# A change to a kernel

A Trainium2 kernel in raw Bass. Each change is traced through the code before it is run; then its result is given, and at the end why.

## The inputs

From the reference program:

~~~python
D_MODEL = 1024
BATCH = 1
SEQ = 1024
DEPTH = 1
DEC_BATCH = 8
DEC_SEQ = 4
PAST_LEN = 2048
PAGE_SIZE = 128
DH = 64
NSA_H = 8
NSA_KVH = 2
NSA_R = NSA_H // NSA_KVH
CMP_L = 32
CMP_S = 16
CMP_HID = 128
SEL_L = 64
SEL_N = 16
WIN = 512
SSD_H = 8
SSD_P = 64
SSD_INNER = SSD_H * SSD_P
SSD_G = 2
SSD_N = 64
SSD_CONV = 4
SSD_CONV_DIM = SSD_INNER + 2 * SSD_G * SSD_N
SSD_CHUNK = 128
DIL_PAIRS = ((128, 1), (512, 4), (2048, 16))
DIL_HG = 4
DIL_H = DIL_HG * len(DIL_PAIRS)
MEM_LEN = 256
MEM_H = 4
MEM_DH = 64
D_FF = 2816
FFN_CONV = 3
Q_BLOCK = 128
EPS = 1e-6
NEG = -1.0e30
FORCE_BONUS = 1.0e4
IN_SIZES = (NSA_H * DH, 6 * NSA_KVH * DH, 3 * NSA_H, SSD_INNER, SSD_CONV_DIM, SSD_H, 3 * DIL_H * DH, 3 * D_MODEL)
IN_COLS = sum(IN_SIZES)
kernel_name = 'hybrid_nsa_ssd_dilated_decoder_step'
~~~

The reference program's inputs, by name, type and shape:

~~~text
x_prompt: float32 [1, 1024, 1024]
x_sample: float32 [8, 4, 1024]
cache_nsa_kv: float32 [1, 160, 128, 4, 2, 64]
cache_nsa_win: float32 [1, 8, 512, 2, 2, 64]
state_ssm: float32 [1, 8, 8, 64, 64]
state_ssd_conv: float32 [1, 8, 3, 768]
cache_dil_w128: float32 [1, 8, 128, 2, 4, 64]
cache_dil_w512: float32 [1, 8, 512, 2, 4, 64]
cache_dil_w2048: float32 [1, 8, 2048, 2, 4, 64]
cache_mem_kv: float32 [1, 8, 256, 2, 4, 64]
state_ffn_conv: float32 [1, 8, 2, 5632]
page_table: int32 [8, 16]
mem_prompt: float32 [1, 256, 1024]
norm_g: float32 [1, 6, 1024]
w_in: float32 [1, 1024, 7968]
nsa_pe: float32 [1, 2, 32, 64]
nsa_cmp_w1: float32 [1, 2, 2048, 128]
nsa_cmp_w2: float32 [1, 2, 128, 64]
ssd_conv_w: float32 [1, 4, 768]
ssd_conv_b: float32 [1, 768]
ssd_dt_bias: float32 [1, 8]
ssd_a_log: float32 [1, 8]
ssd_d: float32 [1, 8]
ssd_norm_g: float32 [1, 512]
w_br_a: float32 [1, 512, 1024]
w_br_b: float32 [1, 512, 1024]
w_br_c: float32 [1, 256, 1024]
w_out: float32 [1, 1024, 1024]
mem_norm_g: float32 [1, 1024]
w_mq: float32 [1, 1024, 256]
w_mkv: float32 [1, 1024, 512]
w_mo: float32 [1, 256, 1024]
ffn_w_up: float32 [1, 1024, 5632]
ffn_conv_w: float32 [1, 3, 5632]
ffn_conv_b: float32 [1, 5632]
ffn_w_down: float32 [1, 2816, 1024]
~~~

## The kernel

This version passes the check below. Parts that the changes do not touch are left out, as marked.

~~~python
from contextlib import ExitStack
import numpy as np
import concourse.bass as bass
from concourse import mybir
F32 = mybir.dt.float32
I32 = mybir.dt.int32
ALU = mybir.AluOpType
ACT = mybir.ActivationFunctionType
AX = mybir.AxisListType
P = 128
D = 1024
DK = D // P
SEQ = 1024
PT = SEQ // P
DB, DT = 8, 4
NS = DB * DT
TOK = SEQ + NS
TILES = [(t * P, P) for t in range(PT)] + [(SEQ, NS)]
PAST = 2048
# ... lines 20 to 22 left out
NSA_H, KVH, NSA_R = 8, 2, 4
CMP_L, CMP_S, HID = 32, 16, 128
SEL_L, SEL_N = 64, 16
WIN = 512
SH, SP, SG, SN = 8, 64, 2, 64
# ... lines 28 to 31 left out
DG = 4
DILH = DG * len(DIL)
MEM = 256
# ... lines 35 to 40 left out
NCMP_P = (SEQ - CMP_L) // CMP_S + 1
NSEL = -(-(PAST + DT) // SEL_L)
C_Q = 0
# ... lines 44 to 67 left out
    def ps(self, name, shape):
        return self.stack.enter_context(self.nc.psum_tensor(f"{self.name}_{name}", shape, F32))
# ... lines 70 to 81 left out
class Lane:
    def __init__(self, steps, pe=None, act=None, dve=None, pool=None, sp=None):
        self.steps = steps
        self.pe, self.act, self.dve, self.pool, self.sp = pe, act, dve, pool, sp
def together(nc, *plan):
    order = sorted((start + (k + 0.5) * length / lane.steps, i)
                   for i, (lane, start, length) in enumerate(plan) for k in range(lane.steps))
    def turns(eng, programs, early=False):
        own = [program(eng) if program else iter(()) for program in programs]
        if early:
            for program in own:
                next(program, None)
        for _, i in order:
            next(own[i], None)
        done = object()
        while own:
            own = [program for program in own if next(program, done) is not done]
    with nc.Block() as block:
        @block.tensor
        def _(pe):
            turns(pe, [lane.pe for lane, _, _ in plan])
        @block.scalar
        def _(act):
            turns(act, [lane.act for lane, _, _ in plan])
        @block.vector
        def _(dve):
            turns(dve, [lane.dve for lane, _, _ in plan])
        @block.gpsimd
        def _(pool):
            clear(nc, pool)
            turns(pool, [lane.pool for lane, _, _ in plan], True)
        @block.sync
        def _(sp):
            turns(sp, [lane.sp for lane, _, _ in plan], True)
class Dense:
    RING = 4
    def __init__(self, nc, st, u_T, ins, proj, graw, parts):
        self.u_T, self.proj, self.graw, self.parts = u_T, proj, graw, parts
        self.third = TOK // 3
        self.w = st.sb("w", [P, 2, max(DK * (n if kind == "proj" else 2 * P) for kind, _, n in parts)])
        self.ob = st.sb("ob", [P, self.RING, max(n if kind == "proj" else self.third for kind, _, n in parts)])
        self.ps = [st.ps(f"ps{i}", [P, 512]) for i in range(2)]
        self.w_in = [st.sem("w0_in"), st.sem("w1_in")]
        self.product = st.sem("product")
        self.copied = [st.sem("copied_even"), st.sem("copied_odd")]
# ... lines 127 to 129 left out
        own = [[(i, j) for j in range(9 if kind == "proj" else 6)] for i, (kind, _, _) in enumerate(parts)]
# ... lines 131 to 137 left out
        for i, (kind, _, _) in enumerate(parts):
# ... lines 139 to 141 left out
    def view(self, i):
        kind, _, n = self.parts[i]
        if kind == "proj":
            return self.w[:, i % 2, 0:DK * n].rearrange("p (k n) -> p k n", n=n)
        return self.w[:, i % 2, 0:DK * 2 * P].rearrange("p (k b n) -> p k b n", b=2, n=P)
    def chunk(self, u):
        i, j = self.units[u]
        kind, _, n = self.parts[i]
# ... lines 150 to 152 left out
        kind, _, n = self.parts[i]
# ... lines 154 to 160 left out
    def load(self, sp, i):
        kind, a, n = self.parts[i]
        if kind == "proj":
            sp.dma_start(self.view(i), self.w_k[:, :, a:a + n]).then_inc(self.w_in[i % 2], 16)
        else:
            for x in range(2):
                m, b = divmod(a + x, 3)
                sp.dma_start(self.view(i)[:, :, x, :], self.w_gate[:, :, b, m * P:(m + 1) * P]).then_inc(self.w_in[i % 2], 16)
    def store(self, sp, u):
        i, j = self.units[u]
        kind, a, n = self.parts[i]
        rows, cols = self.shape(u)
        sp.wait_ge(self.copied[u % 2], u // 2 + 1)
        if self.chunk(u):
            wide_ones = 4 if n % 4 == 0 else 3
            out = self.proj[SEQ:TOK, a:a + wide_ones * cols].rearrange("t (c j) -> c t j", j=cols)
            sp.dma_start(out, self.ob[0:wide_ones * NS, u % self.RING, 0:cols]).then_inc(self.stored[u % self.RING], 16)
            if n % 4:
                sp.dma_start(self.proj[SEQ:TOK, a + 3 * cols:a + n],
                             self.ob[3 * NS:P, u % self.RING, 0:n - 3 * cols]).then_inc(self.stored[u % self.RING], 16)
        elif kind == "proj":
            r0 = TILES[j][0]
            sp.dma_start(self.proj[r0:r0 + rows, a:a + n], self.ob[0:rows, u % self.RING, 0:n]).then_inc(self.stored[u % self.RING], 16)
        else:
            x, c = divmod(j, 3)
            m, b = divmod(a + x, 3)
            sp.dma_start(self.graw[b, m * P:(m + 1) * P, c * self.third:(c + 1) * self.third],
                         self.ob[:, u % self.RING, 0:self.third]).then_inc(self.stored[u % self.RING], 16)
# ... lines 189 to 198 stand in the diff
                kind, a, n = parts[i]
                rows, cols = self.shape(u)
                if j == 0:
# ... lines 202 to 230 stand in the diff
                    eng.wait_ge(self.product, u + 1)
                    if u >= ring:
# ... lines 233 to 241 stand in the diff
        def dve_program(dve):
            return copy_out(dve, dve.tensor_copy, [side for side in range(2) if side not in on_act])
        def sp_program(sp):
# ... lines 245 to 247 left out
            elif not follows:
                self.written(sp, lo)
            yield
            for u in range(lo, hi):
                for i in range(2, len(parts)):
                    if u in self.loaded_from[i]:
                        sp.wait_ge(self.product, self.over[i - 2])
# ... lines 255 to 268 stand in the diff
    tiles = [(r0, m, x_rows(t), u_T, 0) for t, (r0, m) in enumerate(TILES)]
    n, own = len(tiles), len(tiles) + MEM // P
    xt = st.sb("x", [P, RING, D])
# ... lines 272 to 276 left out
    w = st.sb("w", [P, DK, cols])
    rows = junk[:, :].rearrange("p (t c) -> p t c", c=cols)
    ps = st.ps("ps", [P, 4, P])
# ... lines 280 to 285 left out
    def pe_tiles(pe, ts):
        for t in ts:
            m = tiles[t][1]
            for j in range(2):
                pe.wait_ge(scaled, 2 * t + 2)
                if t or j:
                    pe.wait_ge(copied, 2 * t + j)
# ... lines 293 to 304 left out
    def pe_memory(pe):
        yield from pe_tiles(pe, second)
        pe.wait_ge(w_in, 16)
        pe.wait_ge(copied, 2 * own)
# ... lines 309 to 353 left out
    def dve_tiles(dve, ts):
        for t in ts:
            r0, m, _, out_T, g = tiles[t]
            if t + 1 < own:
                scale(dve, t + 1)
            for j in range(2):
                dve.wait_ge(turned, 2 * t + j + 1)
                dve.tensor_tensor(out_T[:, 4 * j:4 * j + 4, r0:r0 + m], ps[:, :, 0:m],
                                  wide(gcol[:, g, 4 * j:4 * j + 4], m), ALU.mult).then_inc(copied, 1)
# ... lines 363 to 369 left out
    def dve_memory(dve):
        yield from dve_tiles(dve, second)
        for t in range(MEM // P):
# ... lines 373 to 375 left out
            dve.tensor_copy(rows[:, t, :], ps[:, :, :].rearrange("p a b -> p (a b)")[:, 0:cols]).then_inc(kv_copied, 1)
# ... lines 377 to 432 left out
def copies_lane(moves, moved):
    def act_program(act):
        for target, source in moves:
# ... lines 436 to 442 stand in the diff
    CW, CX = SEQ, SEQ + WIN + P
    WP = CX + NCMP_P + 1
    raw = st.sb("raw", [P, 4, 4, P])
    q_T = st.sb("q_T", [P, NSA_R, SEQ])
# ... lines 447 to 449 left out
    vcs = st.sb("vcs", [NCMP_P, P])
# ... lines 451 to 454 left out
    probs = st.sb("probs", [P, 3, KVH, WP])
    probs_T = st.sb("probs_T", [P, 4, 4, P])
    tops = st.sb("tops", [P, 3, KVH, 6])
    neg = st.sb("neg", [P, 3, KVH, 3])
# ... lines 459 to 467 stand in the diff
    topped, shifted, exped, inverted, weighted = (st.sem(x) for x in ("topped", "shifted", "exped", "inverted", "weighted"))
    turned, pv, out_made = st.sem("turned"), st.sem("pv"), st.sem("out_made")
    copied = [st.sem("copied_act"), st.sem("copied_dve")]
# ... lines 471 to 475 left out
    def units(i):
# ... lines 477 to 484 left out
        for part in sorted(sel + win + [("cmp", 0, n_cmp(i), TX + 8 * (PT - 1 - i), CX, 4)], key=lambda x: x[1] - x[2]):
            m = part[2] - part[1]
            for unit in out:
                col, last = unit[-1]
                at = col + last[2] - last[1]
# ... lines 490 to 492 left out
            else:
                out.append([(0, part)])
        return out
    def width_of(i, br):
        return (n_cmp(i), (i + 1) * P, min(i + 1, WIN // P + 1) * P)[br]
# ... lines 498 to 502 left out
        both = sel + win
# ... lines 504 to 506 left out
        unit0.append(unit0[-1] + len(units(i)))
        group0.append(group0[-1] + len(blocks(i)))
    def n_units(s):
# ... lines 510 to 525 stand in the diff
    raw_count = [sum(16 * (1 if preps[x][0] == "k" else KVH) for x in range(p % 4, p + 1, 4)) for p in range(len(preps))]
    def pe_program(pe):
        def turn(group, parts):
            if group >= 2:
                pe.wait_ge(copied[group % 2], group // 2)
            for at, src in enumerate(parts):
                mm = pe.transpose(T[group % 2][0:src.shape[1], at, :], src, ident[:, :])
            mm.then_inc(turned, 1)
        def score(s, j):
# ... lines 535 to 548 stand in the diff
            if j == 0:
                pe.wait_ge(weighted, 6 * (s + 1))
            group = group0[s] + j
            turn(group, [probs[:, s % 3, g, c:c + m] for c, m, _, _ in blocks(steps[s][1])[j] for g in range(KVH)])
# ... lines 553 to 565 stand in the diff
        for p in range(len(preps)):
            pe.wait_ge(raw_in[p % 4], raw_count[p])
            turn(p, [raw[:, p % 4, t, :] for t in range(4)])
            yield
        for side in range(2):
            pe.wait_ge(copied[side], len(preps) // 2)
        pe.wait_ge(kv_in, 16 * 4)
        for s in range(2):
# ... lines 574 to 592 stand in the diff
        if group % 2 == 0:
            eng.copy(out, src).then_inc(copied[0], 1)
        else:
            eng.tensor_copy(out, src).then_inc(copied[1], 1)
    def copy_preps(eng, side):
        for group, (_, _, _, out) in enumerate(preps):
# ... lines 599 to 601 left out
    def copy_probs(eng, s, j, side):
        group = group0[s] + j
        if group % 2 == side:
            pairs = blocks(steps[s][1])[j]
            m, w = pairs[0][1], 2 * len(pairs)
            if group >= group0[0] + 4:
# ... lines 608 to 617 stand in the diff
        act.wait_ge(gate_in, 16)
        act.activation(eg[:, :, :], eg[:, :, :], ACT.Exp, scale=-1.0).then_inc(gate_exped, 1)
        yield from copy_preps(act, 0)
        for br in range(3):
            exp(0, br)
        yield
        yield
# ... lines 625 to 643 stand in the diff
            r, i = steps[s]
            u = unit0[s] + j
            if i == 0 and j == 0:
                dve.wait_ge(tables, 2 * (r + 1))
            if j == 0 and s >= 3:
                dve.wait_ge(turned, group0[s - 2])
            parts = units(i)[j]
# ... lines 651 to 657 stand in the diff
        def shift(s):
            i = steps[s][1]
            t = tops[:, s % 3, :, :]
            for g in range(KVH):
                dve.wait_ge(biased[g], unit0[s + 1])
            if i >= 4:
                dve.tensor_tensor(t[:, :, 0:4:2], t[:, :, 0:4:2], t[:, :, 1:4:2], ALU.max).then_inc(topped, 1)
                dve.wait_ge(topped, sum(x >= 4 for _, x in steps[0:s + 1]))
            dve.tensor_scalar(neg[:, s % 3, :, 1:3], t[:, :, 0:4:2], -1.0e20, -(DH ** -0.5), ALU.max, ALU.mult)
            dve.tensor_scalar(neg[:, s % 3, :, 0:1], t[:, :, 4:5], -1.0e20, -(DH ** -0.5), ALU.max, ALU.mult).then_inc(shifted, 1)
        def weight(s):
            r, i = steps[s]
            dve.wait_ge(exped, 6 * (s + 1))
            gate = eg[:, i, :].rearrange("p (g x) -> p g x", g=KVH)[:, :, 3 * r:3 * r + 3]
            dve.scalar_tensor_tensor(rs[:, s % 3], sums[:, s % 3], 1.0e-30, gate, ALU.max, ALU.mult).then_inc(inverted, 1)
            dve.wait_ge(inverted, 2 * s + 1)
            dve.reciprocal(rs[:, s % 3], rs[:, s % 3]).then_inc(inverted, 1)
            dve.wait_ge(inverted, 2 * s + 2)
            for br in range(3):
                for g in range(KVH):
                    x = probs[:, s % 3, g, first_col[br]:first_col[br] + width_of(i, br)]
                    dve.tensor_scalar(x, x, rs[:, s % 3, g, br:br + 1], None, ALU.mult).then_inc(weighted, 1)
# ... lines 680 to 683 left out
        for s in range(2):
            for j in range(n_units(s)):
                bias(s, j)
            shift(s)
            if s == 0:
# ... lines 689 to 704 stand in the diff
                h = g * NSA_R + r
                pool.tensor_scalar(scaled[:, r % 2, g, :], tab[:, :], slopes[:, h:h + 1], None, ALU.mult).then_inc(tables, 1)
        pool.wait_ge(tab_in, 32)
# ... lines 708 to 710 left out
        for _ in range(len(preps) + 2):
            yield
        for s in range(n):
            r, i = steps[s]
            if i == 0 and 1 <= r < NSA_R - 1:
# ... lines 716 to 722 stand in the diff
    def sp_program(sp):
        def load_raw(p):
            kind, x, a, _ = preps[p]
# ... lines 726 to 739 left out
        sp.dma_start(kc[:, :], kc_T[DB, :, 0:NCMP_P]).then_inc(kv_in, 16)
        sp.dma_start(vcs[:, :], vc[DB, 0:NCMP_P, :]).then_inc(kv_in, 16)
        yield
        for p in range(len(preps)):
            if 1 <= p and p + 3 < len(preps):
# ... lines 745 to 747 left out
        yield
        for s in range(n):
            r, i = steps[s]
# ... lines 751 to 762 stand in the diff
    TW = 3 * P
    raw = st.sb("raw", [P, 2, PT, P])
    q_T = st.sb("q_T", [P, 2, SEQ])
# ... lines 766 to 770 left out
    probs = st.sb("probs", [P, 4, 2, 2 * P])
# ... lines 772 to 775 left out
    S = [st.ps(f"S{h}", [P, 2, 2 * P]) for h in range(2)]
    T = [st.ps(f"T{i}", [P, 4, P]) for i in range(2)]
    O = st.ps("O", [P, 2, P])
    raw_in, v_in, tab_in = st.sem("raw_in"), [st.sem("v0_in"), st.sem("v1_in")], st.sem("tab_in")
    scores, biased = st.sem("scores"), [st.sem("biased0"), st.sem("biased1")]
    shifted, exped, turned, pv, out_made = (st.sem(x) for x in ("shifted", "exped", "turned", "pv", "out_made"))
    copied = [st.sem("copied_act"), st.sem("copied_dve")]
# ... lines 783 to 813 left out
    preps = [(which, a) for which in range(2) for a in range(0, PT, 4)]
# ... lines 815 to 818 left out
    pairs = [(s, s + 1) for s in range(0, n_steps, 2)]
# ... lines 820 to 827 left out
    def pe_program(pe):
        def turn(group, parts):
            if group >= 2:
                pe.wait_ge(copied[group % 2], group // 2)
# ... lines 832 to 839 left out
        def score(s):
            n, t = divmod(s, PT)
            if t == 0:
                for x in range(NP - 2, NP):
                    group = prep_group[n, x]
                    pe.wait_ge(copied[group % 2], group // 2 + 1)
            keys = key_tiles(s)
            for h in range(2):
                d = slice(h * DH, (h + 1) * DH)
                if s >= 2:
                    pe.wait_ge(biased[h], s - s % 2)
# ... lines 851 to 853 left out
        def turn_probs(s):
            pe.wait_ge(exped, 2 * (s + 1))
            turn(turn_group[s], [probs[:, s % 4, h, e * P:(e + 1) * P] for e in range(len(key_tiles(s))) for h in range(2)])
        def values(s):
            n, t = divmod(s, PT)
            group, keys = turn_group[s], key_tiles(s)
            if t == 0:
                pe.wait_ge(v_in[n % 2], v_total[n])
            pe.wait_ge(copied[group % 2], group // 2 + 1)
            if s >= 2:
                pe.wait_ge(out_made, s - s % 2)
            for e, tile in enumerate(keys):
                for h in range(2):
                    d = slice(h * DH, (h + 1) * DH)
                    mm = pe.matmul(O[d, s % 2, :], v[:, n % 2, tile, d], probs_T[:, s % 4, 2 * e + h, :],
                                   start=(e == 0), stop=(e == len(keys) - 1))
            mm.then_inc(pv, 1)
# ... lines 871 to 894 left out
    def copy_group(eng, group, out_, src):
        eng.wait_ge(turned, group + 1)
        if group % 2 == 0:
            eng.copy(out_, src).then_inc(copied[0], 1)
        else:
            eng.tensor_copy(out_, src).then_inc(copied[1], 1)
# ... lines 901 to 905 left out
    def copy_probs(eng, s, side):
        group, w = turn_group[s], 2 * len(key_tiles(s))
        if group % 2 == side:
            if s >= 4:
                eng.wait_ge(pv, s - 3)
            copy_group(eng, group, probs_T[:, s % 4, 0:w, :], T[side][:, 0:w, :])
    def act_program(act):
        def exp(s):
            n, t = divmod(s, PT)
            act.wait_ge(shifted, s // 2 + 1)
            for h in range(2):
                x = probs[:, s % 4, h, 0:len(key_tiles(s)) * P]
                act.activation(x, x, ACT.Exp, scale=DH ** -0.5, bias=stat[:, n % 2, t, h:h + 1],
                               accum_out=stat[:, n % 2, t, 2 + h:3 + h]).then_inc(exped, 1)
# ... lines 920 to 937 left out
    def dve_program(dve):
        def bias(s):
            n, t = divmod(s, PT)
            if t == 0:
                dve.wait_ge(tables, 2 * (n + 1))
                if n >= 2:
                    dve.wait_ge(stored, stored_total[n - 2])
            if s >= 4:
                dve.wait_ge(turned, turn_group[s - 4] + 1)
            dve.wait_ge(scores, s - s % 2 + 2)
            keys = len(key_tiles(s))
            cols = slice(0, 2 * P) if keys == 2 else slice(2 * P, TW)
            for h in range(2):
                dve.tensor_tensor_reduce(probs[:, s % 4, h, 0:keys * P], S[h][:, s % 2, 0:keys * P],
                                         scaled[:, 2 * (n % 2) + h, cols], 1.0, -3.0e38, ALU.add, ALU.max,
                                         tops[:, s % 2, h:h + 1]).then_inc(biased[h], 1)
        def shift(a, b):
            n, t = divmod(a, PT)
            for h in range(2):
                dve.wait_ge(biased[h], b + 1)
            dve.tensor_scalar(stat[:, n % 2, t:t + 2, 0:2], tops[:, :, :], -1.0e20, -(DH ** -0.5), ALU.max, ALU.mult).then_inc(shifted, 1)
# ... lines 959 to 961 left out
        def take_out(s):
            n, t = divmod(s, PT)
            dve.wait_ge(pv, s - s % 2 + 2)
            dve.tensor_copy(in_tokens(n, t), tile_like(n, O[:, s % 2, :])).then_inc(out_made, 1)
# ... lines 966 to 988 left out
    def pool_program(pool):
# ... lines 990 to 998 left out
        for _ in range(NP + 1):
            yield
        for a, _ in pairs:
# ... lines 1002 to 1008 left out
    def sp_program(sp):
# ... lines 1010 to 1032 left out
        for _ in range(NP + 1):
            yield
        for s, _ in pairs:
# ... lines 1036 to 1054 left out
def compress_lane(nc, st, ins, proj, kc_T, vc, ident, written):
    assert (NCMP + 1) * CMP_S <= PAST and CMP_L == 2 * CMP_S
    LP = CMP_S // 2
    cols = 2 * KVH * DH
    per_page = PAGE // CMP_S
    rows = st.sb("rows", [P, 2, CMP_S, cols])
# ... lines 1061 to 1066 left out
    bias = st.sb("bias", [P, 2])
# ... lines 1068 to 1072 left out
    T = [st.ps(f"T{i}", [P, 4, P]) for i in range(2)]
    H = [st.ps(f"H{i}", [P, KVH, P]) for i in range(2)]
    both = st.ps("O", [P, 2, P])
    O = [both[:, s, :] for s in range(2)]
# ... lines 1077 to 1079 left out
    copied = [st.sem("copied_act"), st.sem("copied_dve")]
# ... lines 1081 to 1083 left out
    setup, biased, bias_made = st.sem("setup"), st.sem("biased"), st.sem("bias_made")
    seqs = DB + 1
    SUB = 7
# ... lines 1087 to 1094 left out
    def sp_program(sp):
# ... lines 1096 to 1111 left out
        for n in range(seqs):
            for i in range(SUB):
# ... lines 1114 to 1116 left out
                part = (i + SUB - 2) % SUB
# ... lines 1118 to 1124 left out
    def pool_program(pool):
# ... lines 1126 to 1154 left out
    def pe_program(pe):
# ... lines 1156 to 1158 left out
        for n in range(seqs):
# ... lines 1160 to 1174 left out
            for s in range(2):
# ... lines 1176 to 1179 left out
                for l in range(2 * LP):
                    j, lp = divmod(l, LP)
                    r0 = s * KVH * LP + lp
# ... lines 1183 to 1217 left out
    def act_program(act):
        yield
        for n in range(seqs):
            m, blocks = size(n)
            yield from copy_groups(act, n, 0)
            for s in range(2):
# ... lines 1224 to 1228 left out
                act.activation(gate[:, s, :, 0:blocks], H[s][:, :, 0:blocks], ACT.Sigmoid,
                               bias=bias[:, s:s + 1]).then_inc(gated, 1)
# ... lines 1231 to 1238 left out
    def dve_program(dve):
# ... lines 1240 to 1264 left out
def ssd(nc, ins, outs, proj, y_b, ident, beside):
# ... lines 1266 to 1269 left out
    with Stage(nc, "ssd") as st:
# ... lines 1271 to 1310 left out
        R = [st.ps(f"R{i}", [P, NH2, P]) for i in range(2)]
# ... lines 1312 to 1318 left out
        def col(name, c=None):
# ... lines 1320 to 1758 left out
        last = Lane(DB + 2, last_pe, last_act, last_dve, None, last_sp)
        together(nc, *beside, (setup, 0.085, 0.085), (front, 0.145, 0.675), (scan, 0.22, 0.675), (last, 0.9, 0.08))
def nsa_sample_lane(nc, st, ins, proj, kc_T, vc, o_cmp, o_sel, o_win, ident):
    NB, BS = 2, DB // 2
    RS = KVH * NSA_R * DT
# ... lines 1764 to 1775 left out
    vcs = st.sb("vcs", [P, BS, P])
# ... lines 1777 to 1789 left out
    T = [st.ps(f"T{i}", [P, 4, P]) for i in range(2)]
    S = [st.ps(f"S{i}", [P, 512]) for i in range(2)]
    I = st.ps("I", [P, P])
    O = st.ps("O", [P, 3, P])
# ... lines 1794 to 1797 left out
    turned, scores, biased = st.sem("turned"), st.sem("scores"), st.sem("biased")
    copied = [st.sem("copied_even"), st.sem("copied_odd")]
# ... lines 1800 to 1808 left out
    NSTEP = 3 + 4 + 1 + 2 * (SEL_N // 8) + 1 + 2 + 1
# ... lines 1810 to 1819 left out
        for br, o in enumerate((o_cmp, o_win, o_sel)):
# ... lines 1821 to 1849 left out
        rows = proj[t0:t0 + BS * DT, C_KV + 2 * P:C_KV + 6 * P].rearrange("x (i s c) -> x i s c", i=2, s=2)
# ... lines 1851 to 1865 left out
        for _ in range(LEAD):
# ... lines 1867 to 1934 left out
    def copy(dve, g, pairs):
        dve.wait_ge(turned, g + 1)
        for out_, src in pairs:
            mm = dve.tensor_copy(out_, src)
        mm.then_inc(copied[g % 2], 1)
    def turned_into(g, k):
        bank = T[g % 2]
# ... lines 1942 to 1952 left out
        def exp(b, br):
            lo, hi = branch[br]
            act.wait_ge(shifted, b * 3 + br + 1)
            act.activation(sc[:, lo:hi], sc[:, lo:hi], ACT.Exp, bias=stat[:, 1, br:br + 1], scale=DH ** -0.5,
                           accum_out=stat[:, 2, br:br + 1]).then_inc(exped, 1)
# ... lines 1958 to 1972 left out
        for _ in range(LEAD):
# ... lines 1974 to 1993 left out
        for _ in range(LEAD):
# ... lines 1995 to 2008 left out
            def bias(u):
                dve.wait_ge(scores, b * len(units) + u + 1)
                for c, m, dst in units[u]:
                    dve.tensor_tensor(sc[:, dst:dst + m], S[u % 2][:, c:c + m], tab[:, dst:dst + m], ALU.add).then_inc(biased, 1)
            def shift(br, done):
                lo, hi = branch[br]
                dve.wait_ge(biased, b * adds + done)
                link(dve.tensor_reduce(stat[:, 0, br:br + 1], sc[:, lo:hi], AX.X, ALU.max))
                dve.tensor_scalar(stat[:, 1, br:br + 1], stat[:, 0, br:br + 1], -(DH ** -0.5), None, ALU.mult).then_inc(shifted, 1)
# ... lines 2018 to 2109 left out
def dil_sample_lanes(nc, st, ins, proj, o_dil, od_s, ident):
    NG, HD, R = len(DIL), DG * DH, 3
# ... lines 2112 to 2135 left out
    bank = st.ps("T", [P, 4, P])
    T, O = bank[:, 0:3, :], bank[:, :, :].rearrange("p a c -> p (a c)")
# ... lines 2138 to 2280 left out
        at = [0]
# ... lines 2282 to 2384 left out
    third, half = TOK // 3, SEQ // 2
# ... lines 2386 to 2402 left out
        part = st.sb("part", [P, 2, 2, third])
# ... lines 2404 to 2410 left out
        turned, copied = st.sem("turned"), st.sem("copied")
# ... lines 2412 to 2589 left out
def project_down(nc, lhs_T, weight, gain_row, x_rows, out_rows, ident, rows_out):
    KH, HALF, C, PAIRS = FFK // 2, D // 2, D // 4, PT // 2
# ... lines 2592 to 2597 left out
    def after(m, p=PAIRS - 1):
# ... lines 2599 to 2830 left out
def ffn_up(nc, ins, outs, u_T, g_T, w, w_in, taps, ident, moved, rows_out):
    quarter, half = TOK // 4, TOK // 2
    KH = DK // 2
# ... lines 2834 to 2840 left out
    NB = DFF // P
    cut = SEQ - 3 * quarter
# ... lines 2843 to 2851 left out
    with Stage(nc, "ffn") as st:
        S = st.sb("S", [P, 3, KH, P])
        T = st.sb("T", [P, 3, KH, half])
# ... lines 2855 to 2859 left out
        last = st.sb("last", [P, 2, NB, tail])
        ps = [st.ps(f"ps{i}", [P, 512]) for i in range(RING)]
        st_ps = st.ps("st_ps", [P, 2, DB * pad])
        ready = st.sem("ready")
# ... lines 2864 to 2877 left out
        def bank(p, x):
            return ps[ORDER.index((p, x)) % RING]
# ... lines 2880 to 3120 left out
def tail(nc, ins, g_T, u_T, up_w, up_in, w_out_in, keys_in, x_first, mem_kv, x_rows, x2, gain_cols, gain_rows, ident):
    HD, MT, RING, C = DG * DH, MEM // P, 5, D // 4
    SCALE = DH ** -0.5
    mix_T, w_out, SLOT = g_T[:, 0:DK, :], g_T[:, DK:2 * DK, 0:D], 2 * DK
    with Stage(nc, "tail") as st:
# ... lines 3126 to 3138 left out
        probs = st.sb("probs", [P, DG, MEM])
        probs_T = st.sb("probs_T", [P, DG * MT, P])
        q_T = st.sb("q_T", [P, 2, 2, P])
# ... lines 3142 to 3153 left out
        S = [st.ps(f"S{i}", [P, 512]) for i in range(2)]
# ... lines 3155 to 3597 left out
        def c_dve(dve):
            for t in range(PT):
# ... lines 3600 to 3612 left out
                dve.tensor_tensor(probs[:, :, :], probs[:, :, :], wide(stat[:, 3, :], MEM), ALU.mult).then_inc(normed, 1)
# ... lines 3614 to 3619 left out
        def c_act(act):
            for t in range(PT):
# ... lines 3622 to 3636 left out
                act.copy(probs_T[:, 4:8, :], T_c[:, :, :]).then_inc(copied_c, 1)
# ... lines 3638 to 3641 left out
                act.copy(o_T[:, t % 2], T_c[:, 0:2, :]).then_inc(copied_c, 1)
# ... lines 3643 to 3743 left out
def decoder_step(nc, ins, outs):
# ... lines 3745 to 3748 left out
    proj = scratch("proj", [TOK, C_MG])
    kc_T, vc = scratch("kc_T", [DB + 1, P, P]), scratch("vc", [DB + 1, P, P])
# ... lines 3751 to 3755 left out
    ident = const.sb("ident", [P, P])
# ... lines 3757 to 3761 left out
    def x_rows(t):
        r0, m = TILES[t]
# ... lines 3764 to 3770 left out
    def y_rows(t):
        r0, m = TILES[t]
# ... lines 3773 to 3775 left out
    oa_T = scratch("oa_T", [NSA_R, P, SEQ])
# ... lines 3777 to 3779 left out
    with Stage(nc, "mixer") as part:
        u_T = part.sb("u_T", [P, DK, TOK])
# ... lines 3782 to 3785 left out
        with Stage(nc, "d") as d_st:
            dense = Dense(nc, d_st, u_T, ins, proj, graw, parts)
            with Stage(nc, "front") as own_f, Stage(nc, "cmp") as own:
                normed = own_f.sem("normed")
                norm, memory = front_lanes(nc, own_f, ins, outs, u_T, x_rows, ident, ident_in, normed)
                together(nc, (norm, 0, 0.16), (dense.lane(18, ready=normed, settle=False, followed=True), 0.015, 0.225), (dense.lane(18, follows=True), 0.24, 0.66),
                         (compress_lane(nc, own, ins, proj, kc_T, vc, ident, lambda sp: dense.written(sp, 27)), 0.09, 0.91),
                         (memory, 0.25, 0.3))
            with Stage(nc, "nsas") as own:
                together(nc, (dense.lane(72, (), settle=False), 0, 1),
                         (nsa_sample_lane(nc, own, ins, proj, kc_T, vc, o_cmp, o_sel, o_win, ident), 0.01, 0.97))
            with Stage(nc, "dilp") as own, Stage(nc, "dils") as own_s:
                prompt = dil_prompt_lane(nc, own, ins, proj, o_dil, od_T, ident)
                scores, values = dil_sample_lanes(nc, own_s, ins, proj, o_dil, od_s, ident)
                together(nc, (dense.lane(36, settle=False), 0, 1), (prompt, 0.08, 0.9),
# ... lines 3801 to 3807 stand in the diff
        g_T = part.sb("g_T", [P, FFK, TOK])
        taps = part.sb("taps", [P, 4, 2 * (DFF // P)])
        w_out_in = [nc.alloc_semaphore(f"w_out_in{i}") for i in range(4)]
# ... lines 3811 to 3816 left out
        def early_keys(eng):
            for b in range(DB):
                at = b % 2 * MEM * 2
                raw = g_T[:, 2 * DK + 1 + b // 2, at:at + MEM * 2].rearrange("p (t c) -> p t c", c=DG * DH)
# ... lines 3821 to 3825 left out
        with Stage(nc, "up") as inner:
            u_T = inner.sb("u_T", [P, DK, TOK])
# ... lines 3828 to 3838 left out
def constants():
# ... lines 3840 to 3846 left out
    own = p - np.arange(P)[None]
# ... lines 3848 to 3850 left out
        both = banded(p + P - np.arange(2 * P)[None], reach)
# ... lines 3852 to 3874 left out
    last = (PAST + t) // SEL_L
    assert (blk * SEL_L <= PAST).all()
    forced = FORCE * ((blk == 0) | (blk == last) | (blk == last - 1))
    _, t, h = (a.reshape(-1, 1) for a in np.indices((DB, DT, DG)))
# ... lines 3879 to 3907 left out
    arrays, ins, outs = {}, {}, {}
# ... lines 3909 to 3911 left out
        ins[name] = nc.dram_tensor(name, a.shape, mybir.dt.from_np(a.dtype), kind="ExternalInput").ap()
# ... lines 3913 to 3917 left out
~~~

## The check

Each version is built for the chip and then run in the instruction-level simulator with its race detector on. The run must end, and the outputs must be finite and agree with the reference within bounds. A version can fail by a data race, a semaphore race, a deadlock, NaN or inf, wrong values, a read of memory that it has not written, or a refusal by the build. The simulator fills memory that was never written with NaN and refuses most reads of bytes that still belong to an earlier tile.

## Change 1, to the kernel above

~~~diff
--- before.py
+++ after.py
@@ -189,10 +189,12 @@
     def written(self, sp, n_units):
         for s in range(self.RING):
             sp.wait_ge(self.stored[s], self.stored_by(s, n_units))
-    def lane(self, n_units, on_act=(0,), ready=None, settle=True, follows=False, followed=False):
+    def lane(self, n_units, on_act=(0,), ready=None, settle=True, follows=False, followed=False, one_bank=False, turn=1):
         lo, hi = self.taken, self.taken + n_units
         self.taken = hi
         parts, third, ring = self.parts, self.third, self.RING
+        def bank(u):
+            return self.ps[0 if one_bank else u % 2]
         def pe_program(pe):
             for u in range(lo, hi):
                 i, j = self.units[u]
@@ -202,29 +204,31 @@
                     pe.wait_ge(self.w_in[i % 2], self.landed[i])
                 if ready is not None and i <= 1:
                     pe.wait_ge(ready, 2 * (j + 1))
-                if u >= 2:
+                if one_bank:
+                    pe.wait_ge(self.copied[(u - 1) % 2], (u - 1) // 2 + 1)
+                elif u >= 2:
                     pe.wait_ge(self.copied[u % 2], u // 2)
                 for k in range(DK):
                     if self.chunk(u):
                         for c in range(4):
                             c0, c1 = c * cols, min((c + 1) * cols, n)
-                            mm = pe.matmul(self.ps[u % 2][c * NS:(c + 1) * NS, 0:c1 - c0], self.u_T[:, k, SEQ:TOK],
+                            mm = pe.matmul(bank(u)[c * NS:(c + 1) * NS, 0:c1 - c0], self.u_T[:, k, SEQ:TOK],
                                            self.view(i)[:, k, c0:c1], start=(k == 0), stop=(k == DK - 1))
                     elif kind == "proj":
                         r0 = TILES[j][0]
-                        mm = pe.matmul(self.ps[u % 2][0:rows, 0:cols], self.u_T[:, k, r0:r0 + rows], self.view(i)[:, k, :],
+                        mm = pe.matmul(bank(u)[0:rows, 0:cols], self.u_T[:, k, r0:r0 + rows], self.view(i)[:, k, :],
                                        start=(k == 0), stop=(k == DK - 1))
                     else:
                         x, c = divmod(j, 3)
-                        mm = pe.matmul(self.ps[u % 2][:, 0:cols], self.view(i)[:, k, x, :], self.u_T[:, k, c * third:(c + 1) * third],
+                        mm = pe.matmul(bank(u)[:, 0:cols], self.view(i)[:, k, x, :], self.u_T[:, k, c * third:(c + 1) * third],
                                        start=(k == 0), stop=(k == DK - 1))
-                    if k < DK - 1:
+                    if k < DK - 1 and (k + 1) % turn == 0:
                         yield
                 mm.then_inc(self.product, 1)
                 yield
         def copy_out(eng, copy, sides):
             for u in range(lo, hi):
-                for _ in range(DK - 1):
+                for _ in range(DK // turn - 1):
                     yield
                 if u % 2 in sides:
                     rows, cols = self.shape(u)
@@ -233,9 +237,9 @@
                         eng.wait_ge(self.stored[u % ring], self.stored_by(u % ring, u))
                     narrow = self.chunk(u) and 4 * cols - parts[self.units[u][0]][2]
                     if narrow:
-                        copy(self.ob[3 * NS:P, u % ring, 0:cols - narrow], self.ps[u % 2][3 * NS:P, 0:cols - narrow])
+                        copy(self.ob[3 * NS:P, u % ring, 0:cols - narrow], bank(u)[3 * NS:P, 0:cols - narrow])
                         rows = 3 * NS
-                    copy(self.ob[0:rows, u % ring, 0:cols], self.ps[u % 2][0:rows, 0:cols]).then_inc(self.copied[u % 2], 1)
+                    copy(self.ob[0:rows, u % ring, 0:cols], bank(u)[0:rows, 0:cols]).then_inc(self.copied[u % 2], 1)
                 yield
         def act_program(act):
             return copy_out(act, act.copy, on_act)
@@ -255,14 +259,14 @@
                         self.load(sp, i)
                 if u > lo or follows:
                     self.store(sp, u - 1)
-                for _ in range(DK):
+                for _ in range(DK // turn):
                     yield
             if not followed:
                 self.store(sp, hi - 1)
             if settle:
                 yield
                 self.written(sp, hi)
-        return Lane(DK * n_units, pe_program, act_program, dve_program, None, sp_program)
+        return Lane(DK // turn * n_units, pe_program, act_program, dve_program, None, sp_program)
 def front_lanes(nc, st, ins, outs, u_T, x_rows, ident, ident_in, copied):
     RING = 4
     cols = 2 * DG * DH
@@ -436,7 +440,7 @@
             act.dma_start(target, source).then_inc(moved, 16)
             yield
     return Lane(len(moves), act=act_program)
-def nsa_prompt_lane(nc, st, ins, proj, kc_T, vc, oa_T, ident):
+def nsa_prompt_lane(nc, st, ins, proj, kc_T, vc, oa_T, ident, dense):
     assert SEQ // SEL_L <= SEL_N and KVH == 2
     TC, TX = SEQ, SEQ + P
     WT = TX + NCMP_P
@@ -459,9 +463,9 @@
     sums = st.sb("sums", [P, 3, KVH, 3])
     rs = st.sb("rs", [P, 3, KVH, 3])
     oa = st.sb("oa", [P, NSA_R, SEQ])
-    S = [st.ps(f"S{g}", [P, 512]) for g in range(KVH)]
+    S = [[st.ps(f"S{x}{g}", [P, 512]) for g in range(KVH)] for x in range(2)]
     T = [st.ps(f"T{i}", [P, 4, P]) for i in range(2)]
-    O = [st.ps(f"O{i}", [P, P]) for i in range(2)]
+    O = dense.ps[1][:, 0:P]
     raw_in, kv_in, tab_in = [st.sem(f"raw{i}_in") for i in range(4)], st.sem("kv_in"), st.sem("tab_in")
     gate_in, gate_exped, gate_made = st.sem("gate_in"), st.sem("gate_exped"), st.sem("gate_made")
     scores, biased = st.sem("scores"), [st.sem("biased0"), st.sem("biased1")]
@@ -510,16 +514,14 @@
         return len(units(steps[s][1])) if s < n else 0
     def n_groups(s):
         return len(blocks(steps[s][1]))
-    def sections(s):
-        return max(n_units(s + 2), n_pairs(s), 3)
-    def n_pairs(s):
-        return (n_groups(s) + 1) // 2
-    def whole_at(s, j):
-        if j == 0 and s >= 1 and n_pairs(s - 1) == sections(s - 1):
-            return s - 1
-        return s if j == n_pairs(s) else None
-    def pair_of(s, j):
-        return range(2 * j, min(2 * j + 2, n_groups(s)))
+    def half_of(count, x):
+        cut = -(-count // 2)
+        return range(cut) if x == 0 else range(cut, count)
+    def groups_of(s, x, y):
+        part = half_of(n_groups(s), x)
+        return part[0:2] if y == 0 else part[2:]
+    def units_of(s, x):
+        return half_of(n_units(s), x)
     preps = [("k", b, a, k_T[:, b, a * P:(a + 4) * P]) for b in range(2) for a in range(0, PT, 4)]
     preps += [("q", r, a, q_T[:, r, a * P:(a + 4) * P]) for r in range(NSA_R) for a in range(0, PT, 4)]
     assert len(preps) == group0[0]
@@ -535,14 +537,14 @@
             r, i = steps[s]
             u = unit0[s] + j
             for g in range(KVH):
-                if u >= 1:
-                    pe.wait_ge(biased[g], u)
+                if u >= 2:
+                    pe.wait_ge(biased[g], u - 1)
             parts = units(i)[j]
             for at, (col, (kind, a, b, _, _, _)) in enumerate(parts):
                 for g in range(KVH):
                     d = slice(g * DH, (g + 1) * DH)
                     keys = kc[d, a:b] if kind == "cmp" else k_T[d, 0 if kind == "sel" else 1, a:b]
-                    mm = pe.matmul(S[g][:, col:col + b - a], q_T[d, r, i * P:(i + 1) * P], keys, start=True, stop=True)
+                    mm = pe.matmul(S[u % 2][g][:, col:col + b - a], q_T[d, r, i * P:(i + 1) * P], keys, start=True, stop=True)
                     if at == len(parts) - 1:
                         mm.then_inc(scores, 1)
         def turn_probs(s, j):
@@ -553,13 +555,13 @@
         def values(s, j):
             group, last = group0[s] + j, n_groups(s) - 1
             pe.wait_ge(copied[group % 2], group // 2 + 1)
-            if j == 0 and s >= 2:
-                pe.wait_ge(out_made, s - 1)
+            if j == 0 and s >= 1:
+                pe.wait_ge(out_made, s)
             pairs = blocks(steps[s][1])[j]
             for at, (c, m, b, t) in enumerate(pairs):
                 for g in range(KVH):
                     d = slice(g * DH, (g + 1) * DH)
-                    mm = pe.matmul(O[s % 2][d, :], vcs[0:m, d] if b is None else v[:, b, t, d],
+                    mm = pe.matmul(O[d, :], vcs[0:m, d] if b is None else v[:, b, t, d],
                                    probs_T[0:m, group % 4, 2 * at + g, :],
                                    start=(j == 0 and at == 0), stop=(j == last and at == len(pairs) - 1))
             mm.then_inc(pv, 1)
@@ -574,19 +576,18 @@
             for j in range(n_units(s)):
                 score(s, j)
             yield
-        before = []
         for s in range(n):
-            for j in range(sections(s)):
-                for x in pair_of(s, j):
-                    turn_probs(s, x)
-                if j < n_units(s + 2):
+            for x in range(2):
+                for j in groups_of(s, x, 0):
+                    turn_probs(s, j)
+                yield
+                for j in groups_of(s, x, 1):
+                    turn_probs(s, j)
+                for j in units_of(s + 2, x):
                     score(s + 2, j)
-                for x in before:
-                    values(*x)
-                before = [(s, x) for x in pair_of(s, j)]
-                yield
-        for x in before:
-            values(*x)
+                for j in half_of(n_groups(s), x):
+                    values(s, j)
+                yield
         yield
     def copy_group(eng, group, out, src):
         eng.wait_ge(turned, group + 1)
@@ -608,10 +609,10 @@
                 eng.wait_ge(pv, group - group0[0] - 3)
             copy_group(eng, group, probs_T[0:m, group % 4, 0:w, :], T[side][0:m, 0:w, :])
     def act_program(act):
-        def exp(s, br):
+        def exp(s, br, heads=range(KVH)):
             i = steps[s][1]
             act.wait_ge(shifted, s + 1)
-            for g in range(KVH):
+            for g in heads:
                 x = probs[:, s % 3, g, first_col[br]:first_col[br] + width_of(i, br)]
                 act.activation(x, x, ACT.Exp, scale=DH ** -0.5, bias=neg[:, s % 3, g, br:br + 1],
                                accum_out=sums[:, s % 3, g, br:br + 1]).then_inc(exped, 1)
@@ -625,19 +626,23 @@
         def take_out(s):
             r, i = steps[s]
             act.wait_ge(pv, group0[s + 1] - group0[0])
-            act.copy(oa[:, r, i * P:(i + 1) * P], O[s % 2][:, :]).then_inc(out_made, 1)
+            act.copy(oa[:, r, i * P:(i + 1) * P], O).then_inc(out_made, 1)
         for s in range(n):
-            for j in range(sections(s)):
-                for x in pair_of(s, j):
-                    copy_probs(act, s, x, 0)
-                if s + 1 < n and j < 2:
-                    for br in ((1,), (2, 0))[j]:
-                        exp(s + 1, br)
-                if whole_at(s, j) is not None:
-                    take_out(whole_at(s, j))
-                yield
-        if n_pairs(n - 1) == sections(n - 1):
-            take_out(n - 1)
+            for x in range(2):
+                for y in range(2):
+                    for j in groups_of(s, x, y):
+                        copy_probs(act, s, j, 0)
+                    if s >= 1 and x == 0 and y == 0:
+                        take_out(s - 1)
+                    if s + 1 < n and x == 0:
+                        if y == 0:
+                            exp(s + 1, 1, (0,))
+                        else:
+                            exp(s + 1, 1, (1,))
+                            exp(s + 1, 2)
+                            exp(s + 1, 0)
+                    yield
+        take_out(n - 1)
         yield
     def dve_program(dve):
         def bias(s, j):
@@ -651,7 +656,7 @@
             for g in range(KVH):
                 dve.wait_ge(scores, 2 * u + g + 1)
                 for at, (col, (kind, a, b, c0, p0, top)) in enumerate(parts):
-                    mm = dve.tensor_tensor_reduce(probs[:, s % 3, g, p0:p0 + b - a], S[g][:, col:col + b - a],
+                    mm = dve.tensor_tensor_reduce(probs[:, s % 3, g, p0:p0 + b - a], S[u % 2][g][:, col:col + b - a],
                                                   scaled[:, r % 2, g, c0:c0 + b - a], 1.0, -3.0e38, ALU.add, ALU.max,
                                                   tops[:, s % 3, g, top:top + 1])
                 mm.then_inc(biased[g], 1)
@@ -689,16 +694,18 @@
                 weight(0)
             yield
         for s in range(n):
-            for j in range(sections(s)):
-                for x in pair_of(s, j):
-                    copy_probs(dve, s, x, 1)
-                if j == sections(s) - 1 and s + 1 < n:
-                    weight(s + 1)
-                if j < n_units(s + 2):
-                    bias(s + 2, j)
-                    if j == n_units(s + 2) - 1:
-                        shift(s + 2)
-                yield
+            for x in range(2):
+                for y in range(2):
+                    for j in groups_of(s, x, y):
+                        copy_probs(dve, s, j, 1)
+                    if x == 1 and y == 0 and s + 1 < n:
+                        weight(s + 1)
+                    if y == 1:
+                        for j in units_of(s + 2, x):
+                            bias(s + 2, j)
+                        if x == 1 and s + 2 < n:
+                            shift(s + 2)
+                    yield
     def pool_program(pool):
         def scale(r):
             for g in range(KVH):
@@ -716,7 +723,7 @@
                 for g in range(KVH):
                     pool.wait_ge(biased[g], unit0[s])
                 scale(r + 1)
-            for _ in range(sections(s)):
+            for _ in range(4):
                 yield
     def tok(c0, m):
         return proj[0:SEQ, c0:c0 + m].rearrange("(t p) c -> p t c", p=P)
@@ -751,12 +758,12 @@
             if i == 1 and r >= 1:
                 sp.wait_ge(out_made, PT * r)
                 sp.dma_start(oa_T[r - 1], oa[:, r - 1, :]).then_inc(stored, 16)
-            for _ in range(sections(s)):
+            for _ in range(4):
                 yield
         sp.wait_ge(out_made, n)
         sp.dma_start(oa_T[NSA_R - 1], oa[:, NSA_R - 1, :]).then_inc(stored, 16)
         sp.wait_ge(stored, 16 * NSA_R)
-    return Lane(len(preps) + 2 + 1 + sum(sections(s) for s in range(n)), pe_program, act_program, dve_program, pool_program, sp_program)
+    return Lane(len(preps) + 2 + 1 + 4 * n, pe_program, act_program, dve_program, pool_program, sp_program)
 def dil_prompt_lane(nc, st, ins, proj, o_dil, od_T, ident):
     ROUNDS = [(g, pair) for g in (1, 2, 0) for pair in range(2)]
     NR = len(ROUNDS)
@@ -3801,7 +3808,7 @@
                                                   (scores, 0.05, 0.66), (values, 0.3, 0.67))
             ssd(nc, ins, outs, proj, y_b, ident, [(dense.lane(36, settle=False), 0, 1)])
             with Stage(nc, "nsap") as own:
-                together(nc, (dense.lane(36), 0, 1), (nsa_prompt_lane(nc, own, ins, proj, kc_T, vc, oa_T, ident), 0.08, 0.92),
+                together(nc, (dense.lane(36, one_bank=True, turn=2), 0, 1), (nsa_prompt_lane(nc, own, ins, proj, kc_T, vc, oa_T, ident, dense), 0.08, 0.92),
                          (branch_weights_lane(nc, own, proj, o_dil, lse, gates), 0.3, 0.3),
                          (copies_lane(kept + moves, moved), 0, 1))
     with Stage(nc, "feed") as part:
~~~

### Trace

1. Hunks in diff order.
- `Dense.lane`: new `one_bank`, `turn`; `bank(u)` picks `ps[0]` or `ps[u % 2]`; the PE wait on `copied` changes; yields are divided by `turn`; the `Lane` step count follows.
- `nsa_prompt_lane`: takes `dense`; `S` becomes four [P,512] tensors; the two `O` tensors go, and `O` is `dense.ps[1][:, 0:P]`.
- Helpers `half_of`, `groups_of`, `units_of` replace `sections` and its relatives.
- `score` waits `biased[g] >= u - 1` and uses `S[u % 2][g]`; `values` waits `out_made >= s`.
- The PE, ACT and DVE step loops become four turns per step; `exp` takes `heads`; Pool and SP yield four times; steps are `15 + 4 * n`.
- Call site: `dense.lane(36, one_bank=True, turn=2)`, with `dense` passed on.

2. PSUM space. `dense.ps` is 2 x 2 KiB, `S` 4 x 2 KiB, `T` 2 x 2 KiB: 4096 + 8192 + 4096 = 16384 bytes, exactly the 16 KiB per partition that the Trainium skill's page "PSUM — Partial Sum Buffer" gives. Does anything else live there? The dilated stage holds dense 4, S 4, T 4, O 1 and bank 2 KiB, so anything in the enclosing mixer scope has at most 1 KiB, and none if tensors are bank-padded. The body of `branch_weights_lane` is left out; it takes no `ident`. No printed line overfills PSUM, but this total has no slack.

3. Dense counts. Earlier lanes take 18 + 18 + 72 + 36 + 36 = 180 units, so lo = 180, hi = 216. At u = 180 PE waits `copied[1] >= 179 // 2 + 1 = 90`; odd units 1 to 179 are 90. At u = 181 it waits `copied[0] >= 91`, unit 180 included. At u = 215 it waits `copied[0] >= 108`, unit 214 included. Each `copied` semaphore has one incrementing engine in this lane: ACT even, DVE odd. PE therefore never rewrites `ps[0]` while the last copy reads it.
Unit 178 read `ps[0]` on ACT, and the wait at u = 180 names only the odd side. Is that a race? Unit 178 belongs to the previous `nc.Block()`. The new block starts its own PE transposes into `T` and SP loads into `raw` without naming any semaphore of the ssd stage whose space they reuse, so the block boundary has to be what orders them; the same boundary covers unit 178 and unit 179's read of `ps[1]`.

4. Dense turns. With DK = 8 and turn = 2 PE yields after k = 1, 3, 5 and at the end: four turns. `copy_out` yields 8 // 2 - 1 = 3 times, then copies in the fourth turn, where PE increments `product`. SP yields 4 per unit. Steps are 4 * 36 = 144. The wait for u + 1 thus sits one dense turn after the copy of u. The copy of u needs the store of u - 4, which SP issues at the start of u - 3.

5. `S`. Unit u uses `S[u % 2]`, whose previous reader is u - 2. `biased[g] >= u - 1` means units 0 to u - 2 are done. For u = 2 that is count 1, unit 0. DVE waits `scores >= 2 * u + g + 1`, and PE increments g = 0 then g = 1 on the last part; the skill's TensorE page says matmuls start and complete in program order. DVE reads bank `S[u % 2][g]` while PE fills the other pair, so there is no bank conflict.

6. `O`. PE writes it in `values(s, ·)`, ACT reads it in `take_out(s)`, which waits `pv >= group0[s + 1] - group0[0]`, all groups of s. `values(s, 0)` for s >= 1 waits `out_made >= s`, take-outs 0 to s - 1. Both directions close. The two heads write partitions 0 to 63 and 64 to 127, different quadrants, so each head's start clears only its own bits. Dense writes only `ps[0]` here, so nothing else clears bits in this bank.

7. Groups and `probs_T`. `T` holds 4 blocks, two column blocks times KVH, so a group has at most two. At i = 7 there are 8 selected and 5 window tiles, 7 groups, plus one compressed group: 8. The grouping in `blocks` is left out, but the width of `T` and the single `m` per copied group support this count. Halves are then at most 4, and `part[2:]` at most 2. A copy of group q waits `pv` for q - 4. Could that be a value in the same half, which PE issues only after the copies? With at most 4 per half, q - 4 lies in an earlier half. At i = 0 two groups give halves of one. A fifth group would have blocked it; the count does not reach that.

8. Turn order for a middle step s. Every engine follows the same `order`, so if every wait points to an earlier turn or to an earlier place in the same turn, there is no cycle.
- (x=0,y=0): PE turns two groups, needing `weighted` of s, made on DVE in step s - 1. ACT copies, then `take_out(s - 1)`; its `pv` came in the last turn of s - 1. Then `exp(s + 1, 1, (0,))` waits `shifted >= s + 2`, made in the last turn of s - 1.
- (0,1): PE turns the rest, scores units of s + 2, then values. DVE copies first, then biases. PE may wait for bias u - 2 in this same turn, but the scores for it are already issued and the copies need only turns PE has issued. Values then find all copies issued.
- (1,0): DVE `weight(s + 1)` waits `exped >= 6 * (s + 2)`; ACT issued 1 + 1 + 2 + 2 = 6 exps in x = 0.
- (1,1): remaining scores, values, biases, `shift(s + 2)`.
No cycle appears. For s = n - 2 and n - 1, `n_units` is 0 and ranges are empty; shift is guarded.

9. Slot reuse. `bias(s + 2)` now starts before `weight(s + 1)`, in slot (s + 2) % 3, last used by s - 1. Its wait `turned >= group0[s]` covers all transposes of s - 1. `neg` of that slot was read by exp(s - 1), covered by `exped` before `weight(s - 1)`. `sums` is rewritten by exp after `shifted`, later on DVE than the old weight. Pool rescales for r + 1 only after `biased >= unit0[s]`, and the first bias of r + 1 waits `tables`.

10. Tail. SP's `out_made >= n` wait comes in the last nsap turn, the same one in which ACT makes the last take-out. If n = 32, the final turns are near 0.9903 and 0.9968, with the last dense turn at 0.9965 between them. That dense turn needs DVE to copy unit 215, needing the store of 211, issued long before. PE has its weights. So SP being blocked holds nobody; ACT reaches `take_out(n - 1)`. Mid-run, SP at step 8r + 1 waits `out_made >= 8r`, made at the start of step 8r.

11. Correction to step 8's yield totals: PE has 12 + 2 + 4n + 1, ACT 12 + 2 + 4n + 1, DVE 12 + 2 + 4n; the lane claims 15 + 4n. They align.

12. Weighing. The riskiest new access is `O` in the dense bank, closed by `pe.wait_ge(out_made, s)` and by `bank(u)` staying on `ps[0]`. What remains is the exactly full PSUM and the unseen `blocks`. The forecast is a pass.

Verdict before the run: it passes the check (chance of passing: 88 in 100).

### Result

The version passed the check. It also gave the right result on a Trainium2 chip.

## Why change 1 passed

A near version failed with a data race:

~~~text
PsumBankConflict: PSUM bank conflict (core 0): Activation READ(d_ps1) and the earlier DVE READ(d_ps1) both use PSUM bank 1, partitions 0-31, and nothing orders them: the earlier instruction is DVE instruction #1080 and engine Activation is only synchronized with DVE instructions through #1073.
Prior Instruction I-18827 : DVE TensorCopy wait:S[d_stored3]>=768 out=[dt.float32@d_ob_set+1056:[[1408, 128], [1, 352]]] in=[dt.float32@d_ps1_set:[[512, 128], [1, 352]]]  update:S[d_copied_odd]++1
Current Instruction I-18001 : ACT TensorCopy wait:S[nsap_pv]>=5 out=[dt.float32@nsap_oa_set+128:[[4096, 128], [1, 128]]] in=[dt.float32@d_ps1_set+352:[[512, 128], [1, 128]]]  update:S[nsap_out_made]++1
~~~

From that version to this one (the hunks that bear on the fault; 3 others are left out):

~~~diff
--- before.py
+++ after.py
@@ -190,8 +190,10 @@
         for s in range(self.RING):
             sp.wait_ge(self.stored[s], self.stored_by(s, n_units))
-    def lane(self, n_units, on_act=(0,), ready=None, settle=True, follows=False, followed=False):
+    def lane(self, n_units, on_act=(0,), ready=None, settle=True, follows=False, followed=False, one_bank=False, turn=1):
         lo, hi = self.taken, self.taken + n_units
         self.taken = hi
         parts, third, ring = self.parts, self.third, self.RING
+        def bank(u):
+            return self.ps[0 if one_bank else u % 2]
         def pe_program(pe):
             for u in range(lo, hi):
@@ -203,5 +205,7 @@
                 if ready is not None and i <= 1:
                     pe.wait_ge(ready, 2 * (j + 1))
-                if u >= 2:
+                if one_bank:
+                    pe.wait_ge(self.copied[(u - 1) % 2], (u - 1) // 2 + 1)
+                elif u >= 2:
                     pe.wait_ge(self.copied[u % 2], u // 2)
                 for k in range(DK):
@@ -209,15 +213,15 @@
                         for c in range(4):
                             c0, c1 = c * cols, min((c + 1) * cols, n)
-                            mm = pe.matmul(self.ps[u % 2][c * NS:(c + 1) * NS, 0:c1 - c0], self.u_T[:, k, SEQ:TOK],
+                            mm = pe.matmul(bank(u)[c * NS:(c + 1) * NS, 0:c1 - c0], self.u_T[:, k, SEQ:TOK],
                                            self.view(i)[:, k, c0:c1], start=(k == 0), stop=(k == DK - 1))
                     elif kind == "proj":
                         r0 = TILES[j][0]
-                        mm = pe.matmul(self.ps[u % 2][0:rows, 0:cols], self.u_T[:, k, r0:r0 + rows], self.view(i)[:, k, :],
+                        mm = pe.matmul(bank(u)[0:rows, 0:cols], self.u_T[:, k, r0:r0 + rows], self.view(i)[:, k, :],
                                        start=(k == 0), stop=(k == DK - 1))
                     else:
                         x, c = divmod(j, 3)
-                        mm = pe.matmul(self.ps[u % 2][:, 0:cols], self.view(i)[:, k, x, :], self.u_T[:, k, c * third:(c + 1) * third],
+                        mm = pe.matmul(bank(u)[:, 0:cols], self.view(i)[:, k, x, :], self.u_T[:, k, c * third:(c + 1) * third],
                                        start=(k == 0), stop=(k == DK - 1))
-                    if k < DK - 1:
+                    if k < DK - 1 and (k + 1) % turn == 0:
                         yield
                 mm.then_inc(self.product, 1)
@@ -234,7 +238,7 @@
                     narrow = self.chunk(u) and 4 * cols - parts[self.units[u][0]][2]
                     if narrow:
-                        copy(self.ob[3 * NS:P, u % ring, 0:cols - narrow], self.ps[u % 2][3 * NS:P, 0:cols - narrow])
+                        copy(self.ob[3 * NS:P, u % ring, 0:cols - narrow], bank(u)[3 * NS:P, 0:cols - narrow])
                         rows = 3 * NS
-                    copy(self.ob[0:rows, u % ring, 0:cols], self.ps[u % 2][0:rows, 0:cols]).then_inc(self.copied[u % 2], 1)
+                    copy(self.ob[0:rows, u % ring, 0:cols], bank(u)[0:rows, 0:cols]).then_inc(self.copied[u % 2], 1)
                 yield
         def act_program(act):
@@ -462,5 +466,5 @@
     S = [[st.ps(f"S{x}{g}", [P, 512]) for g in range(KVH)] for x in range(2)]
     T = [st.ps(f"T{i}", [P, 4, P]) for i in range(2)]
-    O = [dense.ps[i][:, dense.third:dense.third + P] for i in range(2)]
+    O = dense.ps[1][:, 0:P]
     raw_in, kv_in, tab_in = [st.sem(f"raw{i}_in") for i in range(4)], st.sem("kv_in"), st.sem("tab_in")
     gate_in, gate_exped, gate_made = st.sem("gate_in"), st.sem("gate_exped"), st.sem("gate_made")
@@ -552,13 +556,13 @@
             group, last = group0[s] + j, n_groups(s) - 1
             pe.wait_ge(copied[group % 2], group // 2 + 1)
-            if j == 0 and s >= 2:
-                pe.wait_ge(out_made, s - 1)
+            if j == 0 and s >= 1:
+                pe.wait_ge(out_made, s)
             pairs = blocks(steps[s][1])[j]
             for at, (c, m, b, t) in enumerate(pairs):
                 for g in range(KVH):
                     d = slice(g * DH, (g + 1) * DH)
-                    mm = pe.matmul(O[s % 2][d, :], vcs[0:m, d] if b is None else v[:, b, t, d],
+                    mm = pe.matmul(O[d, :], vcs[0:m, d] if b is None else v[:, b, t, d],
                                    probs_T[0:m, group % 4, 2 * at + g, :],
-                                   start=(j == 0 and at == 0), stop=(j == last and at == len(pairs) - 1), skip_group_check=True)
+                                   start=(j == 0 and at == 0), stop=(j == last and at == len(pairs) - 1))
             mm.then_inc(pv, 1)
         for p in range(len(preps)):
@@ -623,5 +627,5 @@
             r, i = steps[s]
             act.wait_ge(pv, group0[s + 1] - group0[0])
-            act.copy(oa[:, r, i * P:(i + 1) * P], O[s % 2][:, :]).then_inc(out_made, 1)
+            act.copy(oa[:, r, i * P:(i + 1) * P], O).then_inc(out_made, 1)
         for s in range(n):
             for x in range(2):
@@ -3805,5 +3809,5 @@
             ssd(nc, ins, outs, proj, y_b, ident, [(dense.lane(36, settle=False), 0, 1)])
             with Stage(nc, "nsap") as own:
-                together(nc, (dense.lane(36), 0, 1), (nsa_prompt_lane(nc, own, ins, proj, kc_T, vc, oa_T, ident, dense), 0.08, 0.92),
+                together(nc, (dense.lane(36, one_bank=True, turn=2), 0, 1), (nsa_prompt_lane(nc, own, ins, proj, kc_T, vc, oa_T, ident, dense), 0.08, 0.92),
                          (branch_weights_lane(nc, own, proj, o_dil, lse, gates), 0.3, 0.3),
                          (copies_lane(kept + moves, moved), 0, 1))
~~~

The easiest place to break is the bank `dense.ps[1]`, which the prompt lane now uses for `O`. In the near version, `O` was the column range starting at `dense.third` of both dense banks, while the dense lane still alternated `self.ps[u % 2]`. Its message pairs ACT's `take_out` (source `d_ps1_set+352`, waiting on `nsap_pv`) with DVE's copy of an odd dense unit (source `d_ps1_set`, 352 columns, updating `d_copied_odd`). The columns are disjoint, but the bank and partitions are shared. Nothing orders the two copies.

The rule is in the message and in the Trainium skill's PSUM page: two engines must not access one bank and quadrant at once, reads included.

Here `return self.ps[0 if one_bank else u % 2]` with `one_bank=True` keeps every dense matmul and copy of this lane in `ps[0]`, so only PE and ACT touch `ps[1]`. They are ordered by the `pv` wait in `take_out` and by `pe.wait_ge(out_made, s)` in `values`.

Within `ps[0]`, ACT's even copies and DVE's odd ones are chained through PE: `pe.wait_ge(self.copied[(u - 1) % 2], (u - 1) // 2 + 1)` comes before the next unit's matmuls, and their `product` increment comes before the next copy.

The trace in hindsight. The forecast was right. Steps 3 and 6 decided it; step 12 names the bank split.
Step 9: "now starts before `weight(s + 1)`" is false as a change. The old loop also ran `bias(s + 2, 0)` at `j == 0` and the weight only at `sections(s) - 1`, at least 2.
Step 11: "Correction to step 8's yield totals" is false; step 8 gives no totals.
Step 7: "A fifth group would have blocked it" is unproved: `values` of the half's first group waits for that group's copy, not for the fifth's.
Step 7's group counts rest on left-out `blocks`; the near message's `nsap_pv>=5` agrees with 2 + 3 for the first two tiles. Step 2's `branch_weights_lane` and step 10's n = 32 also rest on left-out lines; the pass settles that PSUM fits.

To carry over. When an accumulator moves into a PSUM bank that another lane owns, check every engine that reads or writes that bank, even at disjoint columns, and find the wait that orders each cross-engine pair.
